# A change to a kernel

A Trainium2 kernel in Tile. Each change is traced through the code before it is run; then its result is given, and at the end why.

## The inputs

From the reference program:

~~~python
D_MODEL = 1024
BATCH = 1
SEQ = 512
DEPTH = 1
N_MIXERS = 2
RMS_EPS = 1e-6
DN_HEAD_DIM = 128
DN_HEADS = D_MODEL // DN_HEAD_DIM
DN_WIDTH = DN_HEADS * DN_HEAD_DIM
DN_CONV = 4
DN_CHUNK = 64
DN_IN = 4 * DN_WIDTH + 2 * DN_HEADS
SWA_HEAD_DIM = 64
SWA_HEADS = D_MODEL // SWA_HEAD_DIM
SWA_KV_HEADS = SWA_HEADS // 8
SWA_GROUP = SWA_HEADS // SWA_KV_HEADS
SWA_QKV = (SWA_HEADS + 2 * SWA_KV_HEADS) * SWA_HEAD_DIM
WINDOW = 128
SWA_BLOCK = WINDOW
NUM_BUCKETS = 32
MAX_DISTANCE = 128
D_FF = 4 * D_MODEL
N_DN_LAYERS = (DEPTH + N_MIXERS - 1) // N_MIXERS
N_SWA_LAYERS = DEPTH // N_MIXERS
NSA_HEADS = 8
NSA_KV_GROUPS = 2
NSA_HPG = NSA_HEADS // NSA_KV_GROUPS
NSA_HEAD_DIM = 64
NSA_WIDTH = NSA_HEADS * NSA_HEAD_DIM
NSA_KV_WIDTH = NSA_KV_GROUPS * NSA_HEAD_DIM
CMP_BLOCK = 32
CMP_STRIDE = 16
CMP_HIDDEN = 128
SLC_BLOCK = 64
SLC_TOPK = 16
WINDOW_2 = 512
N_BRANCH = 3
FORCED_SCORE = 1.0e4
MLA_HEADS = 8
MLA_NOPE_DIM = 64
MLA_ROPE_DIM = 32
MLA_V_DIM = 64
Q_BLOCK = 128
def setup_inputs(seed=0):
    out = dict(first_inputs(seed))
    for name, value in second_inputs(seed + 1).items():
        if name != "x":
            out[name + "_2"] = value
    return out
def setup_inputs(seed=0):
    import zlib
    import numpy as np
    out = dict(_drawn_inputs(seed))
    spreads = {}
    factors = {'norm_mix': 2.87,
     'norm_mlp': 3.322,
     'norm_final': 3.005,
     'dn_norm_w': 4.762,
     'ada_b_2': 8.0,
     'norm_g_2': 8.0,
     'cmp_pos_2': 8.0,
     'cmp_k_w1_2': 7.184,
     'cmp_k_w2_2': 6.742,
     'q_norm_g_2': 8.0,
     'w_q_up_2': 3.256,
     'kv_norm_g_2': 8.0,
     'final_norm_g_2': 2.818}
    for name, (base, spread) in spreads.items():
        noise = np.random.default_rng([zlib.crc32(name.encode()), seed]).standard_normal(out[name].shape)
        drawn = base * np.exp(spread * noise) if base else spread * noise
        out[name] = __import__('jax').numpy.asarray(drawn.astype(out[name].dtype))
    for name, factor in factors.items():
        out[name] = (out[name] * factor).astype(out[name].dtype)
    return out
~~~

## The kernel

This version passes the check below. Parts that the changes do not touch are left out, as marked.

~~~python
import numpy as np
import concourse.bass as bass
from concourse import mybir
F32 = mybir.dt.float32
F32R = mybir.dt.float32r
BF16 = mybir.dt.bfloat16
I32 = mybir.dt.int32
AF = mybir.ActivationFunctionType
OP = mybir.AluOpType
AX = mybir.AxisListType
PSUM = bass.MemoryType.PSUM
DRAM = bass.MemoryType.DRAM
P = 128
S = 512
D = 1024
NT = S // P
KO = D // P
H = 8
FF = 4096
EPS = 1e-6
BIG = 1e30
NB2 = 25
ND2 = 16
NL16 = 5
NRAW = 2
ALL = slice(0, S)
class K:
    def __init__(self, tc, A, ctx):
        self.tc, self.nc, self.A = tc, tc.nc, A
        self.n = 0
        e = ctx.enter_context
        self.cp = e(tc.tile_pool(name="cst", bufs=1))
        self.wp = e(tc.tile_pool(name="wgt", bufs=3))
        self.lp = e(tc.tile_pool(name="l16", bufs=NL16))
        self.bp = e(tc.tile_pool(name="big", bufs=NB2))
        self.pp = e(tc.tile_pool(name="ps", bufs=4, space=PSUM))
        self.dp = e(tc.tile_pool(name="drm", bufs=1, space=DRAM))
# ... lines 38 to 41 left out
    def nm(self, s):
        self.n += 1
        return f"{s}_{self.n}"
    def phase(self, ctx, s):
        self.cp = ctx.enter_context(self.tc.tile_pool(name="c" + s, bufs=1))
        self.sp = ctx.enter_context(self.tc.tile_pool(name="s" + s, bufs=2))
    def const(self, name, shape, dt=F32, src=None, eng=None):
        t = self.cp.tile(list(shape), dt, tag=name, name=name)
        if src is not None:
            (eng or self.nc.sync).dma_start(out=t, in_=src)
        return t
    def b(self, s, shape=(P, 512), dt=F32):
        return self.bp.tile(list(shape), dt, tag="b2", name=self.nm(s))
    def d(self, s, shape=(P, 512), dt=F32):
        return self.bp.tile(list(shape), dt, tag="d2", name=self.nm(s), bufs=ND2)
    def big(self, s, shape, dt=F32):
        return self.lp.tile(list(shape), dt, tag="l16", name=self.nm(s))
    def sm(self, s, shape, bufs=2, dt=F32):
        return self.sp.tile(list(shape), dt, tag=s, name=self.nm(s), bufs=bufs)
    def mm(self, s="mm"):
        return self.pp.tile([P, 512], F32, tag="mm", name=self.nm(s))
    def tp(self, s="tp"):
        return self.pp.tile([P, 512], F32, tag="tp", name=self.nm(s), bufs=2)
    def xp(self, s="xp"):
        return self.pp.tile([P, 512], F32, tag="xp", name=self.nm(s), bufs=2)
    def raw(self, s="wraw"):
        return self.wp.tile([P, 1024], F32, tag="wraw", name=self.nm(s), bufs=NRAW)
    def rows(self, src, eng=None):
        t = [self.b("row") for _ in range(2)]
        for i in range(2):
            (eng or self.nc.gpsimd).dma_start(out=t[i], in_=src[i * 512:(i + 1) * 512].partition_broadcast(P))
        return t
    def unit(self, src):
# ... lines 75 to 78 left out
        hi = self.wp.tile([P, 1024], F32R, tag="whi", name=self.nm("whi"))
        lo = self.wp.tile([P, 1024], F32R, tag="wlo", name=self.nm("wlo"))
        dst = raw[:, :n]
        if len(src.shape) == 3:
            dst = dst.rearrange("p (k n) -> p k n", k=src.shape[1])
        nc.sync.dma_start(out=dst, in_=src)
        nc.scalar.copy(hi[:, :n], raw[:, :n])
        nc.vector.tensor_sub(lo[:, :n], raw[:, :n], hi[:, :n])
        return hi, lo
    def mm3(self, ps, l, r, start, stop):
        nc = self.nc
        nc.tensor.matmul(ps, l[0], r[0], start=start, stop=False)
        nc.tensor.matmul(ps, l[0], r[1], start=False, stop=False)
        nc.tensor.matmul(ps, l[1], r[0], start=False, stop=stop)
    def fm(self, ps, u, hT, ts=ALL):
        for k in range(KO):
            w = slice(k * P, (k + 1) * P)
            self.mm3(ps[:, ts], (u[0][:, w], u[1][:, w]), (hT[0][:, k, ts], hT[1][:, k, ts]), k == 0, k == KO - 1)
    def rstd(self, ss, n, out=None):
        nc, w = self.nc, ss.shape[1]
        t = self.sm("rst", [P, 32], 4)[:, :w]
        nc.gpsimd.tensor_scalar(t, ss, 1.0 / n, EPS, OP.mult, OP.add)
        if out is None:
            out = self.sm("rst2", [P, 32], 4)[:, :w]
        nc.gpsimd.tensor_tensor(out, t, self.mhalf[:, :w], OP.pow)
        return out
    def sq(self, xh, out):
        self.nc.scalar.activation(self.b("sq"), xh, AF.Square, accum_out=out)
    def ss(self, xc):
        t = self.sm("ss", [P, 2], 6)
        for g in range(2):
            self.sq(xc[:, g * 512:(g + 1) * 512], t[:, g:g + 1])
        self.nc.gpsimd.tensor_tensor(t[:, 0:1], t[:, 0:1], t[:, 1:2], OP.add)
        return t[:, 0:1]
# ... lines 113 to 126 left out
def deltanet(g, xd):
# ... lines 128 to 140 left out
    def gated(t, ps):
        nc.scalar.activation(t, ps, AF.Tanh, scale=0.5)
        nc.vector.scalar_tensor_tensor(t, t, 1.0, ps, OP.add, OP.mult)
    def z0(c):
        ps = g.mm("z0")
        for k in range(KO):
            u, o = uz[k // 3], (k % 3) * 272
            l = tuple(t[:, k, c * P:(c + 1) * P] for t in hT)
            g.mm3(ps[:, :272], l, (u[0][:, o:o + 272], u[1][:, o:o + 272]), k == 0, k == KO - 1)
        nc.vector.tensor_copy(ba[:, :, c], ps[:, :2 * H])
        z[c][0] = g.b("z")
        gated(z[c][0][:, 0:256], ps[:, 16:272])
# ... lines 153 to 165 left out
    U = H * NT
    v3 = lambda t: t.rearrange("p (h c) -> p h c", h=H)
    p3 = lambda t: t.rearrange("p (c j) -> p c j", c=NT)
    hs = lambda t, h: t[:, h * NT:(h + 1) * NT]
    sm = lambda s: g.sm(s, [P, U], 1)
    av, bv = ba[:, H:, :], ba[:, :H, :]
    beta = sm("beta")
    y, t0, t1, t2 = sm("gy"), sm("g0"), sm("g1"), sm("g2")
# ... lines 174 to 198 left out
    gcd = g.dp.tile([U, P], F32, name="gcd")
# ... lines 200 to 211 left out
    def decays(h):
        X = g.b("X")
        dl[h], du[h] = g.d("dl"), g.d("du")
        nc.gpsimd.tensor_tensor(p3(X), p3(egr[:, h, :]), hs(gcs, h).unsqueeze(2).to_broadcast([P, NT, P]), OP.subtract)
        mb = lambda m: m[:, None, :].to_broadcast([P, NT, P])
        nc.vector.tensor_tensor(p3(dl[h]), p3(X), mb(maskS), OP.add)
        nc.gpsimd.tensor_tensor(p3(du[h]), p3(X), mb(maskU), OP.subtract)
        nc.scalar.activation(dl[h], dl[h], AF.Exp, scale=-1.0)
        nc.scalar.activation(du[h], du[h], AF.Exp)
        nc.scalar.activation(egr[:, h, :], egr[:, h, :], AF.Exp)
    def conv_silu(col, s):
        u = g.unit(A["w_qkv"][col])
        ps = g.mm(s)
        g.fm(ps, u, hT)
        cv, t = g.b(s), g.b("th")
        nc.scalar.activation(cv, ps, AF.Copy, scale=convw[:, col, 3:4])
        for d in range(1, 4):
            nc.vector.scalar_tensor_tensor(cv[:, d:], ps[:, :S - d], convw[:, col, 3 - d:4 - d], cv[:, d:], OP.mult, OP.add)
        nc.scalar.activation(t, cv, AF.Tanh)
        nc.vector.scalar_tensor_tensor(cv, t, 1.0, cv, OP.add, OP.mult)
        return cv
    def tok(src, s):
        pt = g.tp(s)
        for c in range(NT):
            nc.tensor.transpose(pt[:, c * P:(c + 1) * P], src[:, c * P:(c + 1) * P], g.ident)
        return pt
    def colsq(pt, out):
        for c in range(NT):
            junk = g.sm("csq", [P, P], 2)
            nc.scalar.activation(junk, pt[:, c * P:(c + 1) * P], AF.Square, accum_out=out[:, c:c + 1])
    ssk, ssq, rnk, rnq = sm("ssk"), sm("ssq"), sm("rnk"), sm("rnq")
    s_b, s_l, s_r = sm("s_b"), sm("s_l"), sm("s_r")
    kdec = g.big("kdec", [P, H, S])
    qT, kT = [None] * H, [None] * H
    ldr = g.dp.tile([NT, U, 32, 32], F32, name="ldr")
    def system(h):
        q, k = qT[h], kT[h]
        colsq(tok(q, "qt"), hs(ssq, h))
        pt = tok(k, "kt")
        colsq(pt, hs(ssk, h))
        nc.vector.tensor_tensor(p3(kdec[:, h, :]), p3(pt), hs(e_end, h).unsqueeze(2).to_broadcast([P, NT, P]), OP.mult)
        for ss, rn in ((ssk, rnk), (ssq, rnq)):
            nc.gpsimd.tensor_scalar(hs(ss, h), hs(ss, h), EPS, None, OP.add)
            nc.gpsimd.tensor_tensor(hs(rn, h), hs(ss, h), g.mhalf[:, :NT], OP.pow)
            if ss is ssk:
                nc.gpsimd.tensor_tensor(hs(s_b, h), hs(beta, h), hs(rnk, h), OP.mult)
                nc.gpsimd.tensor_tensor(hs(s_l, h), hs(s_b, h), hs(rnk, h), OP.mult)
        pg, pa = g.xp("G"), g.xp("A")
        for c in range(NT):
            cs = slice(c * P, (c + 1) * P)
# ... lines 262 to 270 left out
        for b in range(NT):
            bs = slice(32 * b, 32 * b + 32)
            nc.scalar.dma_start(out=ldr[b, h * NT:(h + 1) * NT].rearrange("u r c -> r u c"), in_=p3(dl[h])[bs, :, bs])
    for h in range(H + 1):
        if h < H:
            qT[h] = conv_silu(h, "q")
        if h == 0:
            decays(0)
        if h < H:
            kT[h] = conv_silu(8 + h, "k")
        if 0 < h < H:
            decays(h)
        if h > 0:
            system(h - 1)
    nc.vector.scalar_tensor_tensor(s_r, s_l, -1.0, e_gc, OP.mult, OP.mult)
    def zcols(n0, n1, i, o, ks):
        w = n1 - n0
        pz = [g.mm("z") for _ in range(NT)]
        for k in range(KO):
            if k % ks == 0:
                if k:
                    yield
                u = g.unit(A["w_z"][:, k:k + ks, n0:n1])
            uo = (k % ks) * w
            for c in range(NT):
                l = tuple(t[:, k, c * P:(c + 1) * P] for t in hT)
                g.mm3(pz[c][:, :w], l, (u[0][:, uo:uo + w], u[1][:, uo:uo + w]), k == 0, k == KO - 1)
        for c in range(NT):
            if i:
                z[c][1] = g.d("z")
            gated(z[c][i][:, o:o + w], pz[c][:, :w])
    for _ in zcols(0, 256, 0, 256, 4):
        pass
    scr = g.big("scr", [P, 4096])
    BL, X, T32, Ys = (scr[:, i * 1024:(i + 1) * 1024] for i in range(4))
    T64, Y2s = scr[0:64, 0:2048], scr[0:64, 2048:4096]
    TT = g.big("TT", [P, U, P])
    nc.gpsimd.memset(TT.rearrange("p u j -> p (u j)"), 0.0)
    nc.scalar.dma_start(out=BL, in_=ldr.rearrange("b u r c -> (b u) (r c)"))
    nc.gpsimd.memset(X, 0.0)
    nc.gpsimd.memset(X[:, 0:1024:33], 1.0)
    B3, X3 = (t.rearrange("p (r c) -> p r c", r=32) for t in (BL, X))
    zc = zcols(256, 768, 1, 0, 2)
    for j in range(31):
        if j in (2, 9, 16):
            next(zc)
        n, w = 31 - j, j + 1
        t3 = Ys[:, :n * w].rearrange("p (r c) -> p r c", r=n)
        nc.vector.tensor_tensor(t3, B3[:, j + 1:, j:j + 1].to_broadcast([P, n, w]), X3[:, j:j + 1, :w].to_broadcast([P, n, w]), OP.mult)
        nc.vector.tensor_tensor(X3[:, j + 1:, :w], X3[:, j + 1:, :w], t3, OP.subtract)
    xdr = g.dp.tile([NT, U, 32, 32], F32, name="xdr")
    nc.scalar.dma_start(out=xdr.rearrange("b u r c -> (b u) (r c)"), in_=X)
    T3, Y3 = (t.rearrange("p (u c) -> p u c", u=U) for t in (T32, Ys))
    for b in range(NT):
        nc.scalar.dma_start(out=T3[32 * b:32 * b + 32], in_=xdr[b].rearrange("u r c -> r u c"))
    for b in range(NT):
        bs = slice(32 * b, 32 * b + 32)
        nc.vector.transpose(TT[bs, :, bs], T3[bs])
    T64v, Y2v = (t.rearrange("p (u c) -> p u c", u=U) for t in (T64, Y2s))
    nc.gpsimd.memset(T64v[0:32, :, 32:64], 0.0)
    nc.gpsimd.tensor_copy(T64v[0:32, :, 0:32], T3[0:32])
    nc.gpsimd.tensor_copy(T64v[32:64, :, 32:64], T3[32:64])
    Lu = lambda u: dl[u // NT][:, (u % NT) * P:(u % NT + 1) * P]
    def merge32(u0, HB=16):
        us = slice(u0, u0 + HB)
        py = g.xp("Y")
        y3 = py.rearrange("p (u c) -> p u c", u=HB)
        for u in range(HB):
            for m in (0, 64):
                a, b = slice(m, m + 32), slice(m + 32, m + 64)
                nc.tensor.matmul(y3[a, u, :], Lu(u0 + u)[b, a], TT[b, u0 + u, b], start=True, stop=True)
        for m in (0, 64):
            nc.scalar.copy(Y3[m:m + 32, us, :], y3[m:m + 32])
        pc, p0 = g.xp("C"), g.xp("C0")
        c3, q3 = (t.rearrange("p (u c) -> p u c", u=HB) for t in (pc, p0))
        for u in range(HB):
            for m in (0, 64):
                a = slice(m, m + 32)
                nc.tensor.matmul(c3[a, u, :], T3[a, u0 + u, :], Y3[a, u0 + u, :], start=True, stop=True)
            nc.tensor.matmul(q3[32:64, u, :], Y3[0:32, u0 + u, :], T3[0:32, u0 + u, :], start=True, stop=True)
        for m in (0, 64):
            nc.scalar.mul(TT[m:m + 32, us, m + 32:m + 64], c3[m:m + 32], -1.0)
        nc.vector.tensor_scalar(T64v[32:64, us, 0:32], q3[32:64], -1.0, None, OP.mult)
    def merge64(u0, HB=8):
        us = slice(u0, u0 + HB)
        py = g.xp("Y2")
        y3 = py[0:64].rearrange("p (u c) -> p u c", u=HB)
        for u in range(HB):
            nc.tensor.matmul(y3[:, u, :], Lu(u0 + u)[64:128, 0:64], TT[64:128, u0 + u, 64:128], start=True, stop=True)
        nc.scalar.copy(Y2v[:, us, :], y3)
        pc = g.xp("C2")
        c3 = pc[0:64].rearrange("p (u c) -> p u c", u=HB)
        for u in range(HB):
            nc.tensor.matmul(c3[:, u, :], T64v[:, u0 + u, :], Y2v[:, u0 + u, :], start=True, stop=True)
        nc.vector.tensor_scalar(TT[0:64, us, 64:128], c3, -1.0, None, OP.mult)
    for u0 in (0, 16):
        merge32(u0)
    for u0 in range(0, U, 8):
        merge64(u0)
    for _ in zc:
        pass
    vb = g.big("vb", [P, H, S])
    og = [None, None]
    st = [g.d("S") for _ in range(2)]
    sv = lambda h: st[h // 4][:, (h % 4) * P:(h % 4 + 1) * P]
    o2 = {}
    R, V = {}, {}
    def scan_a(c, h):
        cs, u = slice(c * P, (c + 1) * P), h * NT + c
        if c == 0:
            R[c, h] = vb[:, h, cs]
            return
        if h % 4 == 0:
            R[c, -1 - h // 4] = g.d("R")
        r = R[c, h] = R[c, -1 - h // 4][:, (h % 4) * P:(h % 4 + 1) * P]
        pk = g.mm("kS")
        nc.tensor.matmul(pk[:, :P], kT[h][:, cs], sv(h), start=True, stop=True)
        nc.vector.scalar_tensor_tensor(r, pk[:, :P], s_r[:, u:u + 1], vb[:, h, cs], OP.mult, OP.add)
    def scan_b(c, h):
        u = h * NT + c
        if h % 4 == 0:
            V[c, -1 - h // 4] = g.d("V")
        v = V[c, h] = V[c, -1 - h // 4][:, (h % 4) * P:(h % 4 + 1) * P]
        pv = g.mm("V")
        nc.tensor.matmul(pv[:, :P], TT[:, u, :], R[c, h], start=True, stop=True)
        nc.scalar.copy(v, pv[:, :P])
    def scan_c(c, h):
        cs, u = slice(c * P, (c + 1) * P), h * NT + c
        if h == 0:
            o2[c] = [g.b("o") for _ in range(2)] + [g.sm("oss", [P, H], 2)]
        v = V[c, h]
        po = g.xp("o")
        if c:
            nc.tensor.matmul(po[:, :P], qT[h][:, cs], sv(h), start=True, stop=False)
        if c < NT - 1:
            pS = g.mm("dS")
            nc.tensor.matmul(pS[:, :P], kdec[:, h, cs], v, start=True, stop=True)
        nc.tensor.matmul(po[:, :P], du[h][:, cs], v, start=(c == 0), stop=True)
        if c == 0:
            nc.vector.tensor_copy(sv(h), pS[:, :P])
        elif c < NT - 1:
            nc.vector.scalar_tensor_tensor(sv(h), sv(h), e_last[:, u:u + 1], pS[:, :P], OP.mult, OP.add)
        o = o2[c][h // 4][:, (h % 4) * P:(h % 4 + 1) * P]
        nc.vector.tensor_copy(o, po[:, :P])
        junk = g.sm("csq", [P, P], 2)
        nc.scalar.activation(junk, po[:, :P], AF.Square, accum_out=o2[c][2][:, h:h + 1])
    def scan_out(c):
        cs = slice(c * P, (c + 1) * P)
        if og[0] is None:
            og[:] = [g.big(f"og{i}", [P, H, S], F32R) for i in range(2)]
        rq, ss = rnq[:, c::NT], o2[c][2]
        t, rs = g.sm("ot", [P, H], 2), g.sm("ors", [P, H], 2)
        nc.gpsimd.tensor_tensor(t, rq, rq, OP.mult)
        nc.gpsimd.tensor_tensor(t, t, ss, OP.mult)
        nc.gpsimd.tensor_scalar(t, t, 1.0 / (P * P), EPS, OP.mult, OP.add)
        nc.gpsimd.tensor_tensor(rs, t, g.mhalf[:, :H], OP.pow)
        nc.gpsimd.tensor_tensor(rs, rs, rq, OP.mult)
        nc.gpsimd.tensor_scalar(rs, rs, 0.5 * P ** -0.5, None, OP.mult)
        for i in range(2):
            pt = g.tp("oT")
            for j in range(4):
                h, js = 4 * i + j, slice(j * P, (j + 1) * P)
                nc.vector.scalar_tensor_tensor(o2[c][i][:, js], o2[c][i][:, js], rs[:, h:h + 1], z[c][i][:, js], OP.mult, OP.mult)
                nc.tensor.transpose(pt[:, js], o2[c][i][:, js], g.ident)
            hi, lo = (t_[:, 4 * i:4 * i + 4, cs] for t_ in og)
            pv = pt.rearrange("p (h t) -> p h t", h=4)
            nc.scalar.activation(hi, pv, AF.Copy, scale=normw[:, 0:1])
            nc.vector.scalar_tensor_tensor(lo, pv, normw[:, 0:1], hi, OP.mult, OP.subtract)
    seq = [(c, h) for c in range(NT) for h in range(H)]
    def scan_step(i):
        if i < len(seq):
            scan_a(*seq[i])
        if 0 <= i - 1 < len(seq):
            scan_b(*seq[i - 1])
        if 0 <= i - 2 < len(seq):
            c, h = seq[i - 2]
            scan_c(c, h)
            if h == H - 1:
                scan_out(c)
    vs = {}
    for h in range(H + 1):
        if h < H:
            vs[h] = conv_silu(16 + h, "v")
        if h:
            nc.vector.tensor_tensor(p3(vb[:, h - 1, :]), p3(tok(vs.pop(h - 1), "vt")), hs(s_b, h - 1).unsqueeze(2).to_broadcast([P, NT, P]), OP.mult)
            scan_step(h - 1)
    for i in range(H, len(seq) + 2):
        scan_step(i)
    x1 = g.big("x1", [P, NT, D])
    for c in range(NT):
        nc.sync.dma_start(out=x1[:, c, :], in_=xd[c * P:(c + 1) * P, :])
    return x1, lambda evac: tm_gemm(g, A["dn_w_out"], lambda k, c: tuple(t[:, k, c * P:(c + 1) * P] for t in og), KO, evac, tail=3)
def tm_gemm(g, w, lT, nk, evac, k0=0, tail=1):
    for n in range(2):
        ns = slice(n * 512, (n + 1) * 512)
        ps = [g.mm("tm") for _ in range(NT)]
        nu = nk // 2
        last = nu - (tail if n else 1)
        def part(c, i, u):
            for k in (2 * i, 2 * i + 1):
                uo = (k % 2) * 512
                g.mm3(ps[c], lT(k, c), (u[0][:, uo:uo + 512], u[1][:, uo:uo + 512]), k == 0, k == nk - 1)
# ... lines 473 to 477 left out
        for c in range(NT):
            for i, u in enumerate(us):
                part(c, last + i, u)
            evac(c, n, ns, ps[c])
def split(g, src, hi, lo, gain=None):
    nc = g.nc
    if gain is None:
        nc.scalar.copy(hi, src)
        nc.vector.tensor_sub(lo, src, hi)
    else:
        nc.scalar.activation(hi, src, AF.Copy, scale=gain)
        nc.vector.scalar_tensor_tensor(lo, src, gain, hi, OP.mult, OP.subtract)
def mlp(g, x, out_proj, final, fill):
    nc, A = g.nc, g.A
    gain = g.rows(A["norm_mlp"])
    hT = [None, None]
    st = {}
    def evac(c, n, ns, ps):
        nc.vector.tensor_tensor(x[:, c, ns], x[:, c, ns], ps, OP.add)
        if n == 0:
            st[c] = g.sm("ss", [P, 2], 6)
        g.sq(x[:, c, ns], st[c][:, n:n + 1])
        if n == 1:
            if c == 0:
                hT[:] = [g.big(f"hT{i}", [P, KO, S], F32R) for i in range(2)]
            t = st[c]
            nc.gpsimd.tensor_tensor(t[:, 0:1], t[:, 0:1], t[:, 1:2], OP.add)
            g.norm_T(x[:, c, :], g.rstd(t[:, 0:1], D), gain, hT, c)
    out_proj(evac)
    if 'd_x1' in A: nc.sync.dma_start(out=A['d_x1'].rearrange('(c p) d -> p c d', p=P), in_=x)
    NH = FF // P // 2
    for half in range(2):
        hid = []
        def up(f, ps):
            t = g.b("rl")
            nc.scalar.activation(t, ps, AF.Relu)
            nc.vector.tensor_tensor(t, t, t, OP.mult)
            hl = [g.d("hid", dt=F32R), g.b("hid", dt=F32R)]
            split(g, t, *hl)
            hid.append(hl)
            if fill:
                fill.pop(0)()
        f0 = 0
        if half == 0:
            f0 = 3
            us = [g.unit(A["w_up"][f]) for f in range(f0)]
            pss = [g.mm("up") for _ in range(f0)]
            for ts in (slice(0, 256), slice(256, 512)):
                for u, ps in zip(us, pss):
# ... lines 527 to 529 left out
        for f in range(f0, NH):
            u = g.unit(A["w_up"][half * NH + f])
            ps = g.mm("up")
            g.fm(ps, u, hT)
            up(f, ps)
        def evac2(c, n, ns, ps):
            nc.vector.tensor_tensor(x[:, c, ns], x[:, c, ns], ps, OP.add)
            if half:
                final(c, n, ns)
        tm_gemm(g, A["w_down"], lambda k, c: tuple(t[:, c * P:(c + 1) * P] for t in hid[k]), NH, evac2, half * NH, tail=3 if half else 1)
NSA_SC = 0.125
TWO_PI = 2.0 * np.pi
PI_C = [6.28125, 0.0019350051879882812, 3.0199159819880037e-07, 2.0667027991e-13]
MAGIC = 12582912.0
# ... lines 544 to 550 left out
    def start():
        t = g.rows(A["c"])
        for i in range(2):
            th = g.b("th")
            nc.scalar.activation(th, t[i], AF.Tanh, scale=0.5)
            nc.vector.scalar_tensor_tensor(t[i], th, 1.0, t[i], OP.add, OP.mult)
        crs.extend(t)
    part = g.const("modp", [P, 24, 2])
    def piece(i):
        w = g.raw("ada")
        nc.sync.dma_start(out=w, in_=A["ada_w"][i])
        for h in range(2):
            hs = slice(h * 512, (h + 1) * 512)
            nc.vector.scalar_tensor_tensor(w[:, hs], w[:, hs], 0.5, crs[h], OP.mult, OP.mult, accum_out=part[:, i, h:h + 1])
    def finish():
        nc.vector.tensor_tensor(mod, part[:, :, 0], part[:, :, 1], OP.add)
        nc.vector.tensor_tensor(mod, mod, adab, OP.add)
        nc.vector.scalar_tensor_tensor(gn, mod[:, 8:16], 1.0, gn, OP.add, OP.mult)
        rows["shift"], rows["gain"] = row(mod[:, 0:8]), row(gn)
    def row(col):
        out = []
        for h in range(2):
            pg = g.xp("row")
            for j in range(4):
                k = 4 * h + j
                nc.tensor.matmul(pg[:, j * P:(j + 1) * P], col[:, k:k + 1].to_broadcast([P, P]), g.ident, start=True, stop=True)
            t = g.b("row")
            nc.scalar.copy(t, pg)
            out.append(t)
        return out
# ... lines 581 to 584 left out
def rope_tables(g, fill):
# ... lines 586 to 588 left out
    rd = g.dp.tile([P, S], F32, name="rope_d")
# ... lines 590 to 606 left out
        p3 = pt.rearrange("p (c f) -> p c f", c=NT)
# ... lines 608 to 610 left out
    def table(kind):
        out = []
        for r0, w in (((0, 32), (64, 32)), ((32, 16), (96, 16)))[kind]:
            t = g.b("trig")
            for i in range(P // w):
                nc.gpsimd.dma_start(out=t[i * w:(i + 1) * w, :], in_=rd[r0:r0 + w, :])
            out.append(t)
        return out
    return table, tt
def rope(g, a, b, tab, o1, o2, tmp):
    nc = g.nc
    sin, cos = tab
    t1, t2 = tmp
    nc.vector.tensor_tensor(o1, a, cos, OP.mult)
    nc.vector.tensor_tensor(t1, b, sin, OP.mult)
    nc.gpsimd.tensor_tensor(o1, o1, t1, OP.subtract)
    nc.vector.tensor_tensor(o2, b, cos, OP.mult)
    nc.vector.tensor_tensor(t2, a, sin, OP.mult)
    nc.gpsimd.tensor_tensor(o2, o2, t2, OP.add)
def block2(g, x, out):
    nc, A = g.nc, g.A
    fill = []
    G = type("G", (), {})()
# ... lines 634 to 637 left out
    def masks():
        st = [g.b("bfs") for _ in range(2)]
        for i, w in ((0, 512), (1, 256)):
            nc.gpsimd.dma_start(out=st[i][:, :w], in_=A["msk2"][:, i * 512:i * 512 + w])
            nc.vector.tensor_copy(bfc.rearrange("p m j -> p (m j)")[:, i * 512:i * 512 + w], st[i][:, :w])
        G.nf = g.rows(A["norm_final"])
        G.tabN = table(0)
# ... lines 645 to 654 left out
    st = {}
    def final(c, n, ns):
# ... lines 657 to 665 left out
        if c == 0:
            hT.extend(g.big(f"hT{i}", [P, KO, S], F32R) for i in range(2))
        s2 = g.sm("ss2", [P, 2], 4)
        nc.gpsimd.tensor_tensor(s2, t[:, 0:3:2], t[:, 1:4:2], OP.add)
# ... lines 670 to 677 left out
    def rest():
        block2_rest(g, x, out, hT, G, table, tabT, gate_row, identb, caus, bfc, val0, ones, eighth, qng, kvg)
    return fill, final, rest
def block2_rest(g, x, out, hT, G, table, tabT, gate_row, identb, caus, bfc, val0, ones, eighth, qng, kvg):
# ... lines 682 to 685 left out
    ut = [g.unit(A["w_tm"][:, k0:k1, :]) for k0, k1 in ((0, 3), (3, 6), (6, 8))]
    vs, vw = (g.b(s, [P, NT, P]) for s in ("vs", "vw"))
    gl = g.const("gl", [P, NT, 24])
    kr = g.const("kr", [P, NT, 32])
    for c in range(NT):
        ps = g.mm("tm2")
        for k in range(KO):
            u, o = ut[k // 3], (k % 3) * 312
            l = tuple(t[:, k, c * P:(c + 1) * P] for t in hT)
            g.mm3(ps[:, :312], l, (u[0][:, o:o + 312], u[1][:, o:o + 312]), k == 0, k == KO - 1)
        nc.scalar.copy(vs[:, c, :], ps[:, 0:128])
        nc.scalar.copy(vw[:, c, :], ps[:, 128:256])
        nc.vector.tensor_copy(gl[:, c, :], ps[:, 256:280])
# ... lines 699 to 701 left out
    def proj(i, s):
        ps = g.mm(s)
        g.fm(ps, g.unit(A["w_fm"][i]), hT)
        return ps
    def roped(pa, pb, tab, sc=None):
        o, t = [g.b("ro") for _ in range(2)], [g.b("rt") for _ in range(2)]
        rope(g, pa, pb, tab, o[0], o[1], t)
        parts = []
        for v in o:
            hl = [g.b("rp", dt=F32R) for _ in range(2)]
            split(g, v, hl[0], hl[1], sc)
            parts.append(hl)
        return parts
    kst = g.big("kst", [P, 2, 4, S], F32R)
    qst = g.big("qst", [P, H, S], F32R)
    pk = proj(0, "k"), proj(1, "k")
    kp = roped(*pk, tabN)
    for i in range(2):
        kd = g.dp.tile([2, 4, 32, S], F32, name=f"kd{i}")
        for half in range(2):
            nc.scalar.dma_start(out=kd[half].rearrange("i p t -> (i p) t"), in_=kp[half][i].bitcast(F32))
        for r in range(4):
            nc.scalar.dma_start(out=kst[r * 32:r * 32 + 32, i].bitcast(F32), in_=kd[r % 2].rearrange("i p t -> p i t"))
    for gr in range(2):
        pq = proj(2 + 2 * gr, "q"), proj(3 + 2 * gr, "q")
        qp = roped(*pq, tabN, eighth[:, 0:1])
        qd = g.dp.tile([4, 4, 32, S], F32, name=f"qd{gr}")
# ... lines 729 to 732 left out
    kcst, vblk = compressed(g, proj, tabN, fill)
    pcT = [None, None]
    def cmp_soft(gr, c):
        cs = slice(c * P, (c + 1) * P)
        if c == 0:
            pcT[gr] = g.b("pcT")
        pc = pcT[gr]
        ps = g.mm("sc")
        nc.tensor.matmul(ps[:, :P], identb, bfc[:, 2 + c, :], start=True, stop=False, skip_group_check=True)
        for i in range(4):
            h = 4 * gr + i
            for part in range(2):
                nc.tensor.matmul(ps[:, 32 * i:32 * i + 32], qst[:, h, cs], kcst[:, part, gr, :], start=False, stop=(part == 1), skip_group_check=True)
        p3 = ps[:, :P].rearrange("p (h n) -> p h n", h=4)
        m, sm_ = g.sm("cm", [P, 4], 3), g.sm("cs", [P, 4], 3)
        e = g.sm("ce", [P, 4, 32], 3)
        nc.vector.tensor_reduce(m, p3, axis=AX.X, op=OP.max)
        nc.vector.tensor_tensor(e, p3, m.unsqueeze(2).to_broadcast([P, 4, 32]), OP.subtract)
        nc.scalar.activation(e, e, AF.Exp)
        nc.vector.tensor_reduce(sm_, e, axis=AX.X, op=OP.add)
        nc.vector.reciprocal(sm_, sm_)
        gv = gl[:, c, 12 * gr:12 * gr + 12:3]
        if c == 0:
            nc.vector.scalar_tensor_tensor(sm_, sm_, val0[:, 0:1], gv, OP.mult, OP.mult)
        else:
            nc.vector.tensor_tensor(sm_, sm_, gv, OP.mult)
        nc.gpsimd.tensor_tensor(e, e, sm_.unsqueeze(2).to_broadcast([P, 4, 32]), OP.mult)
        pt = g.tp("pcT")
        nc.tensor.transpose(pt[:, :P], e.rearrange("p h n -> p (h n)"), g.ident)
        nc.scalar.copy(pc[:, cs], pt[:, :P])
    mix = [None] * 8
    zs = {}
    def soft(ps, ext, scale, f):
        m = g.sm("mx", [P, 1], 8)
        nc.vector.tensor_reduce(m, ps[:, :ext], axis=AX.X, op=OP.max, negate=True)
        if scale is None:
            scale = 1.0
        else:
            nc.gpsimd.tensor_tensor(m, m, scale, OP.mult)
        p = g.b("p")
        nc.scalar.activation(p[:, :ext], ps[:, :ext], AF.Exp, bias=m, scale=scale, accum_out=f)
        return p
    def pv(ps, vt, c, fs, po, start):
        ext = (c + 1) * P
        pts = []
        for p, f in zip(ps, fs):
            nc.vector.tensor_scalar(p[:, :ext], p[:, :ext], f, None, OP.mult)
        for i, p in enumerate(ps):
            pt = g.tp("pT")
            for kb in range(c + 1):
                nc.tensor.transpose(pt[:, kb * P:(kb + 1) * P], p[:, kb * P:(kb + 1) * P], g.ident)
            t = g.b("pT")
            (nc.scalar.copy if i else nc.vector.tensor_copy)(t[:, :ext], pt[:, :ext])
            pts.append(t)
        for kb in range(c + 1):
            for i, t in enumerate(pts):
                nc.tensor.matmul(po[i], vt(kb, i), t[:, kb * P:(kb + 1) * P], start=start and kb == 0, stop=kb == c, skip_group_check=True)
    def gate_z(i):
        pz = proj(11 + i, "z")
        t = zs[i] = g.b("z2")
        nc.scalar.activation(t, pz, AF.Tanh, scale=0.5)
        nc.vector.scalar_tensor_tensor(t, t, 1.0, pz, OP.add, OP.mult)
    def finish(po, i):
        z = zs.pop(i)
        nc.vector.scalar_tensor_tensor(z, po, 0.5, z, OP.mult, OP.mult)
        if 'd_mix' in A: nc.sync.dma_start(out=A['d_mix'][i], in_=z)
        mix[i] = [g.d("mix", dt=F32R) for _ in range(2)]
        split(g, z, *mix[i])
    acc, keep = {}, {}
    def nsa_s(pr, c):
        gr, ext, cs = pr // 2, (c + 1) * P, slice(c * P, (c + 1) * P)
        f4 = g.sm("f4", [P, 4], 3)
        pl = []
        for i in range(4):
            h, br = 2 * pr + i // 2, i % 2
            ps = g.mm("s")
            for part in range(2):
                nc.tensor.matmul(ps[:, :ext], qst[:, h, cs], kst[:, part, 2 * br + gr, :ext], start=(part == 0), stop=False, skip_group_check=True)
# ... lines 811 to 817 left out
    def nsa_o(pr, c):
        gr, cs = pr // 2, slice(c * P, (c + 1) * P)
        if c == 0:
            acc[pr] = g.xp("oN")
            nc.tensor.matmul(acc[pr], bfc[:, 2 + NT, :], bfc[:, 0:4, :].rearrange("p m j -> p (m j)"), start=True, stop=False, skip_group_check=True)
        po = acc[pr]
        pl, f4 = keep.pop((pr, c))
        for br in range(2):
            vt = (vs, vw)[br]
            pv([pl[br], pl[2 + br]], lambda kb, i: vt[:, kb, gr * 64:gr * 64 + 64], c, [f4[:, 2 * i + br:2 * i + br + 1] for i in range(2)],
               [po[i * 64:i * 64 + 64, cs] for i in range(2)], False)
        if c == NT - 1:
            nc.tensor.matmul(po, vblk[:, gr, pr % 2, :], pcT[gr], start=False, stop=True, skip_group_check=True)
            finish(po, pr)
    for gr in range(2):
        for c in range(NT):
            fill.append(lambda gr=gr, c=c: cmp_soft(gr, c))
        fill.append(lambda gr=gr: gate_z(2 * gr))
        fill.append(lambda gr=gr: gate_z(2 * gr + 1))
    M = mla(g, proj, roped, kr, table, tabT, qng, kvg, ones, soft, pv, finish, identb, caus, fill, gate_z)
    nsa = [(pr, c) for pr in range(4) for c in range(NT)]
    units = [(nsa_s, nsa_o, u) for u in nsa] + [(M.s, M.o, (p, c)) for p in range(4) for c in range(NT)]
    fill_at = spread(fill, len(units), M)
    j = 0
    for i in range(len(units) + 1):
        if i < len(units):
            units[i][0](*units[i][2])
        lim = fill_at[i] if i < len(fill_at) else len(fill)
        while j < lim:
            fill[j]()
# ... lines 848 to 853 left out
    def evac(c, n, ns, ps):
# ... lines 855 to 861 left out
        if n:
            nc.gpsimd.tensor_tensor(t[:, 0:1], t[:, 0:1], t[:, 1:2], OP.add)
            r = g.rstd(t[:, 0:1], D)
            for h in range(2):
                hs = slice(h * 512, h * 512 + 512)
                nc.vector.scalar_tensor_tensor(x[:, c, hs], x[:, c, hs], r, gfin[h], OP.mult, OP.mult)
                nc.sync.dma_start(out=out[c * P:(c + 1) * P, hs], in_=x[:, c, hs])
    tm_gemm(g, A["w_out_2"], lambda k, c: tuple(t[:, c * P:(c + 1) * P] for t in mix[k]), 8, evac, tail=3)
def spread(fill, n, M):
    need = {2: M.n_cmp0, 6: M.n_cmp0 + 2, 10: M.n_cmp1, 14: M.n_cmp1 + 2}
    need.update(M.need)
    out, lo = [], 0
    pts = sorted(need.items())
    for i in range(n):
        nxt = next(((u, v) for u, v in pts if u >= i), (n - 1, len(fill)))
        u, v = nxt
        v = max(v, lo)
        lo = lo + -(-(v - lo) // (u - i + 1))
        out.append(lo)
    return out
def compressed(g, proj, tabN, fill):
# ... lines 883 to 888 left out
    def one(j):
        pk = proj(6 + j, "kc")
        kd = g.b("kcd", [P, 2, 256])
        nc.scalar.copy(kd, pk.rearrange("p (i s) -> p s i", s=2))
        k2 = g.raw("kc2")[:, :768].rearrange("p (g i) -> p g i", g=3)
        nc.gpsimd.memset(k2[:, 2, :], 0.0)
        nc.gpsimd.tensor_copy(k2[:, 2, 0:16], cpos)
        for s in range(2):
            for gr in range(2):
                nc.scalar.dma_start(out=k2[64 * s:64 * s + 64, gr, :], in_=kd[64 * gr:64 * gr + 64, s, :])
        ph = g.mm("hid")
        for l in range(16):
            if l % 8 == 0:
                w1 = g.raw("w1")
                nc.sync.dma_start(out=w1, in_=A["cmp_w1"][j][:, l * P:(l + 8) * P])
            nc.tensor.matmul(ph[:, :93], w1[:, (l % 8) * P:(l % 8 + 1) * P], k2[:, :, l:l + 241:8], start=(l == 0), stop=(l == 15))
        bias = g.sm("hb", [P, 1], 2)
        nc.vector.tensor_copy(bias, ph[:, 62:63])
        hid, th = g.sm("hid", [P, 62], 2), g.sm("hth", [P, 62], 2)
        nc.vector.tensor_scalar(hid, ph[:, :62], bias, 0.5, OP.add, OP.mult)
        nc.scalar.activation(th, hid, AF.Tanh)
        nc.vector.scalar_tensor_tensor(hid, th, 1.0, hid, OP.add, OP.mult)
        po = g.mm("cmpo")
        if j == 0:
            for i in range(2):
                nc.tensor.matmul(po[0:32, 64 * i:64 * i + 62], w2[:, 0, 32 * i:32 * i + 32], hid, start=True, stop=True)
            v = lambda i: po[0:32, 64 * i:64 * i + 62].rearrange("p (g n) -> p g n", g=2)
            o = [g.sm("ko", [32, 2, 32], 2) for _ in range(2)]
            t = [g.sm("kt", [32, 2, 31], 2) for _ in range(2)]
            tab = tuple(tb[0:32, 31:512:16][:, None, :].to_broadcast([32, 2, 31]) for tb in tabN)
            for i in range(2):
                nc.vector.memset(o[i], 0.0)
            rope(g, v(0), v(1), tab, o[0][:, :, 0:31], o[1][:, :, 0:31], t)
            for i in range(2):
                hl = [g.sm("kp", [32, 2, 32], 4, F32R) for _ in range(2)]
                split(g, o[i], hl[0], hl[1])
                for part in range(2):
                    for d in range(2):
                        r = 64 * d + 32 * i
                        nc.scalar.dma_start(out=kcst[r:r + 32, part].bitcast(F32), in_=hl[part].bitcast(F32))
        else:
            for gr in range(2):
                for i in range(4):
                    nc.tensor.matmul(po[32 * i:32 * i + 31, 64 * gr:64 * gr + 64], hid[:, 31 * gr:31 * gr + 31], w2[:, 1, :], start=True, stop=True)
                for i in range(4):
                    nc.scalar.copy(vblk[32 * i:32 * i + 31, gr, i // 2, (i % 2) * 64:(i % 2) * 64 + 64], po[32 * i:32 * i + 31, 64 * gr:64 * gr + 64])
    fill.append(lambda: one(0))
    fill.append(lambda: one(1))
    return kcst, vblk
def mla(g, proj, roped, kr, table, tabT, qng, kvg, ones, soft, pv, finish, identb, caus, fill, gate_z):
    nc, A = g.nc, g.A
    M = type("M", (), {})()
# ... lines 941 to 943 left out
    def latent_q(i):
        ps = proj(8 + i, "cq")
        sq[i] = g.b("cqs")
        nc.scalar.activation(sq[i], ps, AF.Square)
        cq[i] = [g.b("cq", dt=F32R) for _ in range(2)]
        split(g, ps, cq[i][0], cq[i][1], qng[:, i:i + 1])
        if i == 0:
            return
        pr = g.tp("ssq")
        for c in range(NT):
            for j in range(2):
# ... lines 955 to 959 left out
    def latent_kv():
        ps = proj(10, "ckv")
        s_, raw = g.b("cqs"), g.b("ckr")
        nc.scalar.activation(s_, ps, AF.Square)
        nc.scalar.activation(raw, ps, AF.Copy, scale=kvg[:, 0:1])
        pr = g.tp("ssk")
        for c in range(NT):
            nc.tensor.matmul(pr[:, c:c + 1], s_[:, c * P:(c + 1) * P], ones, start=True, stop=True)
        ssk = g.sm("mss", [P, NT], 2)
        nc.vector.tensor_copy(ssk, pr[:, 0:NT])
        rk = g.rstd(ssk, 128)
        pr = g.tp("rkb")
        for c in range(NT):
            nc.tensor.matmul(pr[:, c * P:(c + 1) * P], rk[:, c:c + 1].to_broadcast([P, P]), g.ident, start=True, stop=True)
        nc.vector.tensor_tensor(raw, raw, pr, OP.mult)
        ck.extend(g.b("ckv", dt=F32R) for _ in range(2))
        split(g, raw, ck[0], ck[1])
    def rope_key():
        o = g.b("kro", [P, NT, 4, 32])
        t1, t2 = (g.sm("krt", [P, NT, 16], 2) for _ in range(2))
        k1, k2 = kr[:, :, 0:16], kr[:, :, 16:32]
        sn, cn = tabT[:, 0], tabT[:, 1]
        for dst, a, b, op in ((0, k1, k2, OP.subtract), (16, k2, k1, OP.add)):
            nc.vector.tensor_tensor(t1, a, cn, OP.mult)
            nc.vector.tensor_tensor(t2, b, sn, OP.mult)
            nc.vector.tensor_tensor(o[:, :, 0, dst:dst + 16], t1, t2, op)
        hi = g.sm("krh", [P, NT, 32], 1, F32R)
        nc.vector.tensor_copy(hi, o[:, :, 0, :])
        nc.vector.tensor_sub(o[:, :, 2, :], o[:, :, 0, :], hi)
        nc.vector.tensor_copy(o[:, :, 3, :], o[:, :, 2, :])
        nc.vector.tensor_copy(o[:, :, 0, :], hi.bitcast(F32))
        nc.vector.tensor_copy(o[:, :, 1, :], hi.bitcast(F32))
        pt = g.tp("krT")
        for c in range(NT):
            nc.tensor.transpose(pt[:, c * P:(c + 1) * P], o[:, c].rearrange("p r f -> p (r f)"), g.ident)
        T["krs"] = g.b("krs", dt=F32R)
        nc.scalar.copy(T["krs"], pt)
    def q_rope():
        T["tab"] = table(1)
        T["wq"] = []
        for i in range(2):
            u = g.unit(A["w_q_up"][:, i, 0:256])
            T["wq"].append(u)
        pp = []
        for j in range(2):
            ps = g.mm("qup")
            for k in range(2):
                u = T["wq"][k]
                g.mm3(ps, (u[0][:, j * P:(j + 1) * P], u[1][:, j * P:(j + 1) * P]), cq[k], k == 0, k == 1)
            pp.append(ps)
        T["qrs"] = qrs = g.big("qrs", [P, H, S], F32R)
        qp = roped(*pp, T["tab"])
        qd = g.dp.tile([2, 2, H, 16, S], F32, name="qrd")
        for i in range(2):
            for half in range(2):
                nc.scalar.dma_start(out=qd[i, half].rearrange("h p t -> (h p) t"), in_=qp[half][i].bitcast(F32))
                for rep in range(2):
                    r = 64 * rep + 32 * i + 16 * half
                    nc.scalar.dma_start(out=qrs[r:r + 16].bitcast(F32), in_=qd[i, half].rearrange("h p t -> p h t"))
    def values():
        uk = g.unit(A["w_kv_up"][:, 512:])
        T["vm"] = [g.b("vm") for _ in range(NT)]
        for c in range(NT):
            ps = g.mm("vm")
            g.mm3(ps, tuple(t[:, c * P:(c + 1) * P] for t in ck), (uk[0][:, :512], uk[1][:, :512]), True, True)
            nc.scalar.copy(T["vm"][c], ps)
    def prep(p):
        uq = g.unit(A["w_q_up"][:, :, 256 + p * P:384 + p * P])
        ps = g.mm("qup")
        for k in range(2):
            g.mm3(ps, (uq[0][:, k * P:(k + 1) * P], uq[1][:, k * P:(k + 1) * P]), cq[k], k == 0, k == 1)
        hl = [g.b("qn", dt=F32R) for _ in range(2)]
        split(g, ps, hl[0], hl[1])
        uk = g.unit(A["w_kv_up"][:, p * P:(p + 1) * P])
        ps = g.mm("kn")
        g.mm3(ps, (uk[0][:, :P], uk[1][:, :P]), ck, True, True)
        kl = [g.b("kn", dt=F32R) for _ in range(2)]
        split(g, ps, kl[0], kl[1])
        T["st", p] = pst = g.big("pst", [P, 6, S], F32R)
        for hh in range(2):
            hs = slice(64 * hh, 64 * hh + 64)
            for d in range(2):
                ds = slice(64 * d, 64 * d + 64)
                for i, src in enumerate((hl[d], kl[0], kl[1])):
                    nc.scalar.dma_start(out=pst[ds, 3 * hh + i, :].bitcast(F32), in_=src[hs].bitcast(F32))
    keep, acc = {}, {}
    def s(p, c):
        ext, cs = (c + 1) * P, slice(c * P, (c + 1) * P)
        f2 = g.sm("f2", [P, 2], 3)
        pst, qrs, krs = T["st", p], T["qrs"], T["krs"]
        pl = []
        for hh in range(2):
            ps = g.mm("s")
            q, k1, k2 = (pst[:, 3 * hh + i, :] for i in range(3))
            nc.tensor.matmul(ps[:, :ext], q[:, cs], k1[:, :ext], start=True, stop=False, skip_group_check=True)
# ... lines 1055 to 1060 left out
    def o(p, c):
        cs = slice(c * P, (c + 1) * P)
        if c == 0:
            acc[p] = g.xp("oM")
        po, (pl, f2) = acc[p], keep.pop((p, c))
        vm = T["vm"]
        pv(pl, lambda kb, i: vm[kb][:, (2 * p + i) * 64:(2 * p + i) * 64 + 64], c, [f2[:, i:i + 1] for i in range(2)],
           [po[i * 64:i * 64 + 64, cs] for i in range(2)], True)
        if c == NT - 1:
            finish(po, 4 + p)
# ... lines 1071 to 1080 left out
def fm_pack(w):
    k, n = w.shape
    return np.ascontiguousarray(w.reshape(k // P, P, n // P, P).transpose(2, 1, 0, 3)).reshape(n // P, P, k)
def tm_pack(w):
    k, n = w.shape
    return np.ascontiguousarray(w.reshape(k // P, P, n).transpose(1, 0, 2))
def col_pack(v):
    return np.ascontiguousarray(v.reshape(-1, P).T)
def pack(I):
    I = {k: np.asarray(v) for k, v in I.items()}
# ... lines 1091 to 1128 left out
    q, kc, vc, ks, vs, kw, vw, gl, zn, cq, ckv, kr, zm = (w[:, off[m]:off[m + 1]] for m in range(13))
# ... lines 1130 to 1146 left out
def body(tc, A):
    from contextlib import ExitStack
    with ExitStack() as ctx:
        g = K(tc, A, ctx)
        with ExitStack() as c1:
            g.phase(c1, "1")
            x, out_proj = deltanet(g, A["x"])
        with ExitStack() as c2:
            g.phase(c2, "2")
            fill, final, rest = block2(g, x, A["out"])
            mlp(g, x, out_proj, final, fill)
            rest()
def kernel(**inputs):
# ... lines 1160 to 1164 left out
    for name, a in pack(inputs).items():
        arrays[f"in_{name}_dram"] = a
        A[name] = nc.dram_tensor(f"in_{name}_dram", a.shape, mybir.dt.from_np(a.dtype), kind="ExternalInput").ap()
    A["out"] = nc.dram_tensor("out_0_dram", (S, D), F32, kind="ExternalOutput").ap()
# ... lines 1169 to 1173 left out
~~~

## The check

Each version is built for the chip and then run in the instruction-level simulator with its race detector on. The run must end, and the outputs must be finite and agree with the reference within bounds. A version can fail by a data race, a semaphore race, a deadlock, NaN or inf, wrong values, a read of memory that it has not written, or a refusal by the build. The simulator fills memory that was never written with NaN and refuses most reads of bytes that still belong to an earlier tile. Tile gives a tile its slot at its first write; tiles of one tag take their slots in the order in which the code first writes them, while other ready work may be reordered; a deadlock over slots is found when the kernel is built. The race detector takes semaphore waits and drains, with what follows from them, as order. Queue order serves between TensorE's matmuls and transposes, except in the row-tile case below; on another engine it does not order a compute instruction's write after an earlier compute instruction's read, whatever the distance. It also counts as data races, when nothing orders them, two engines on one PSUM bank and 32-partition quadrant, reads included; two matmuls from different row tiles of one tiling mode into one bank and quadrant; and two Pool instructions in which different Q7 cores both read or both write the same 16 partitions, the cores being counted from each operand's start partition. A wait on an engine's compute instruction covers its earlier compute instructions. Most reads of SBUF or PSUM bytes last written under another tensor's name are refused, padding included.

## Change 1, to the kernel above

~~~diff
--- before.py
+++ after.py
@@ -19,7 +19,7 @@
 FF = 4096
 EPS = 1e-6
 BIG = 1e30
-NB2 = 25
+NB2 = 28
 ND2 = 16
 NL16 = 5
 NRAW = 2
@@ -310,10 +310,17 @@
     nc.gpsimd.memset(X, 0.0)
     nc.gpsimd.memset(X[:, 0:1024:33], 1.0)
     B3, X3 = (t.rearrange("p (r c) -> p r c", r=32) for t in (BL, X))
-    zc = zcols(256, 768, 1, 0, 2)
+    vb, vs = [None] * H, {}
+    def values(h):
+        if h < H:
+            vs[h] = conv_silu(16 + h, "v")
+        if h:
+            vb[h - 1] = g.b("vb")
+            nc.vector.tensor_tensor(p3(vb[h - 1]), p3(tok(vs.pop(h - 1), "vt")), hs(s_b, h - 1).unsqueeze(2).to_broadcast([P, NT, P]), OP.mult)
+    NV = 6
     for j in range(31):
-        if j in (2, 9, 16):
-            next(zc)
+        if j % 5 == 1 and j // 5 < NV:
+            values(j // 5)
         n, w = 31 - j, j + 1
         t3 = Ys[:, :n * w].rearrange("p (r c) -> p r c", r=n)
         nc.vector.tensor_tensor(t3, B3[:, j + 1:, j:j + 1].to_broadcast([P, n, w]), X3[:, j:j + 1, :w].to_broadcast([P, n, w]), OP.mult)
@@ -367,37 +374,29 @@
         merge32(u0)
     for u0 in range(0, U, 8):
         merge64(u0)
-    for _ in zc:
-        pass
-    vb = g.big("vb", [P, H, S])
     og = [None, None]
-    st = [g.d("S") for _ in range(2)]
-    sv = lambda h: st[h // 4][:, (h % 4) * P:(h % 4 + 1) * P]
-    o2 = {}
-    R, V = {}, {}
+    sc = g.big("sc", [P, H, S])
+    sv = lambda h: sc[:, h // 4, (h % 4) * P:(h % 4 + 1) * P]
+    o2, R, V = {}, {}, {}
     def scan_a(c, h):
         cs, u = slice(c * P, (c + 1) * P), h * NT + c
         if c == 0:
-            R[c, h] = vb[:, h, cs]
+            R[c, h] = vb[h][:, cs]
             return
-        if h % 4 == 0:
-            R[c, -1 - h // 4] = g.d("R")
-        r = R[c, h] = R[c, -1 - h // 4][:, (h % 4) * P:(h % 4 + 1) * P]
+        r = R[c, h] = sc[:, 2 + h // 4, (h % 4) * P:(h % 4 + 1) * P]
         pk = g.mm("kS")
         nc.tensor.matmul(pk[:, :P], kT[h][:, cs], sv(h), start=True, stop=True)
-        nc.vector.scalar_tensor_tensor(r, pk[:, :P], s_r[:, u:u + 1], vb[:, h, cs], OP.mult, OP.add)
+        nc.vector.scalar_tensor_tensor(r, pk[:, :P], s_r[:, u:u + 1], vb[h][:, cs], OP.mult, OP.add)
     def scan_b(c, h):
         u = h * NT + c
-        if h % 4 == 0:
-            V[c, -1 - h // 4] = g.d("V")
-        v = V[c, h] = V[c, -1 - h // 4][:, (h % 4) * P:(h % 4 + 1) * P]
+        v = V[c, h] = sc[:, 4 + h // 4, (h % 4) * P:(h % 4 + 1) * P]
         pv = g.mm("V")
         nc.tensor.matmul(pv[:, :P], TT[:, u, :], R[c, h], start=True, stop=True)
         nc.scalar.copy(v, pv[:, :P])
     def scan_c(c, h):
         cs, u = slice(c * P, (c + 1) * P), h * NT + c
         if h == 0:
-            o2[c] = [g.b("o") for _ in range(2)] + [g.sm("oss", [P, H], 2)]
+            o2[c] = [sc[:, 6 + i, :] if c % 2 else g.d("o") for i in range(2)] + [g.sm("oss", [P, H], 2)]
         v = V[c, h]
         po = g.xp("o")
         if c:
@@ -447,14 +446,15 @@
             scan_c(c, h)
             if h == H - 1:
                 scan_out(c)
-    vs = {}
-    for h in range(H + 1):
-        if h < H:
-            vs[h] = conv_silu(16 + h, "v")
-        if h:
-            nc.vector.tensor_tensor(p3(vb[:, h - 1, :]), p3(tok(vs.pop(h - 1), "vt")), hs(s_b, h - 1).unsqueeze(2).to_broadcast([P, NT, P]), OP.mult)
-            scan_step(h - 1)
-    for i in range(H, len(seq) + 2):
+    for h in range(NV, H + 1):
+        values(h)
+    zc = zcols(256, 768, 1, 0, 2)
+    for i in range(len(seq) + 2):
+        if i in (0, 2, 4):
+            next(zc)
+        if i == 6:
+            for _ in zc:
+                pass
         scan_step(i)
     x1 = g.big("x1", [P, NT, D])
     for c in range(NT):
@@ -745,7 +745,7 @@
                 nc.tensor.matmul(ps[:, 32 * i:32 * i + 32], qst[:, h, cs], kcst[:, part, gr, :], start=False, stop=(part == 1), skip_group_check=True)
         p3 = ps[:, :P].rearrange("p (h n) -> p h n", h=4)
         m, sm_ = g.sm("cm", [P, 4], 3), g.sm("cs", [P, 4], 3)
-        e = g.sm("ce", [P, 4, 32], 3)
+        e = g.b("ce", [P, 4, 32])
         nc.vector.tensor_reduce(m, p3, axis=AX.X, op=OP.max)
         nc.vector.tensor_tensor(e, p3, m.unsqueeze(2).to_broadcast([P, 4, 32]), OP.subtract)
         nc.scalar.activation(e, e, AF.Exp)
@@ -904,7 +904,8 @@
             nc.tensor.matmul(ph[:, :93], w1[:, (l % 8) * P:(l % 8 + 1) * P], k2[:, :, l:l + 241:8], start=(l == 0), stop=(l == 15))
         bias = g.sm("hb", [P, 1], 2)
         nc.vector.tensor_copy(bias, ph[:, 62:63])
-        hid, th = g.sm("hid", [P, 62], 2), g.sm("hth", [P, 62], 2)
+        ht = g.b("hid")
+        hid, th = ht[:, 0:62], ht[:, 64:126]
         nc.vector.tensor_scalar(hid, ph[:, :62], bias, 0.5, OP.add, OP.mult)
         nc.scalar.activation(th, hid, AF.Tanh)
         nc.vector.scalar_tensor_tensor(hid, th, 1.0, hid, OP.add, OP.mult)
@@ -913,14 +914,16 @@
             for i in range(2):
                 nc.tensor.matmul(po[0:32, 64 * i:64 * i + 62], w2[:, 0, 32 * i:32 * i + 32], hid, start=True, stop=True)
             v = lambda i: po[0:32, 64 * i:64 * i + 62].rearrange("p (g n) -> p g n", g=2)
-            o = [g.sm("ko", [32, 2, 32], 2) for _ in range(2)]
-            t = [g.sm("kt", [32, 2, 31], 2) for _ in range(2)]
+            kw = g.b("ko")
+            o = [kw[0:32, i * 64:i * 64 + 64].rearrange("p (g n) -> p g n", g=2) for i in range(2)]
+            t = [kw[0:32, 128 + i * 64:190 + i * 64].rearrange("p (g n) -> p g n", g=2) for i in range(2)]
+            kr_ = g.b("kp", dt=F32R)
             tab = tuple(tb[0:32, 31:512:16][:, None, :].to_broadcast([32, 2, 31]) for tb in tabN)
             for i in range(2):
                 nc.vector.memset(o[i], 0.0)
             rope(g, v(0), v(1), tab, o[0][:, :, 0:31], o[1][:, :, 0:31], t)
             for i in range(2):
-                hl = [g.sm("kp", [32, 2, 32], 4, F32R) for _ in range(2)]
+                hl = [kr_[0:32, (2 * i + m) * 64:(2 * i + m) * 64 + 64].rearrange("p (g n) -> p g n", g=2) for m in range(2)]
                 split(g, o[i], hl[0], hl[1])
                 for part in range(2):
                     for d in range(2):
@@ -976,14 +979,15 @@
         split(g, raw, ck[0], ck[1])
     def rope_key():
         o = g.b("kro", [P, NT, 4, 32])
-        t1, t2 = (g.sm("krt", [P, NT, 16], 2) for _ in range(2))
+        kt = g.b("krt")
+        t1, t2 = (kt[:, i * 64:i * 64 + 64].rearrange("p (c f) -> p c f", c=NT) for i in range(2))
         k1, k2 = kr[:, :, 0:16], kr[:, :, 16:32]
         sn, cn = tabT[:, 0], tabT[:, 1]
         for dst, a, b, op in ((0, k1, k2, OP.subtract), (16, k2, k1, OP.add)):
             nc.vector.tensor_tensor(t1, a, cn, OP.mult)
             nc.vector.tensor_tensor(t2, b, sn, OP.mult)
             nc.vector.tensor_tensor(o[:, :, 0, dst:dst + 16], t1, t2, op)
-        hi = g.sm("krh", [P, NT, 32], 1, F32R)
+        hi = g.b("krh", [P, NT, 32], F32R)
         nc.vector.tensor_copy(hi, o[:, :, 0, :])
         nc.vector.tensor_sub(o[:, :, 2, :], o[:, :, 0, :], hi)
         nc.vector.tensor_copy(o[:, :, 3, :], o[:, :, 2, :])
~~~

### Trace

1. The hunks, in order.
 - `NB2` goes from 25 to 28: tag `b2` gains three 2 KiB slots.
 - In the solve loop, `next(zc)` is replaced by `values(h)`. It runs `conv_silu(16 + h, "v")` (tags `mm`, `b2`, weights), and `vb` becomes eight `b2` tiles instead of one `l16` tile.
 - After the merges, the drain of `zc` goes. `sc` (`l16`) replaces `vb`; rows 0-1 hold the state, 2-3 R, 4-5 V, 6-7 o for odd c. For even c, o is `g.d("o")`.
 - The scan loop now holds `zc = zcols(256, 768, 1, 0, 2)`, advanced at i = 0, 2, 4 and finished at i = 6.
 - `ce`, `hid`, `hth`, `ko`, `kt`, `kp`, `krt` and `krh` move from small tags to `b2` tiles.

2. Space. Growth is 3 x 2048 = 6144 bytes. The small tags removed in phase 2 are ce 3 x 512, hid and hth 4 x 248, ko 2 x 256, kt 2 x 248, kp 4 x 256, krt 2 x 256 and krh 512, which is 5584 bytes before padding. Phase 2 thus grows by about half a KiB. Phase 1 grows by 6 KiB. The printed large pools come to 56 + 32 + 80 + 24 + 8 = 200 KiB, and the Trainium skill's SBUF page puts usable space at about 208 KiB. The constants and some phase 1 buffers are in left-out lines, so the total cannot be formed; this stays an open, minor risk.

3. Tag `b2` in `values`. Held at this point: qT 8, kT 8, `z[c][0]` 4, so 20. Trip h = 0 adds cv and th: 22. Trip h = 3 holds vb0..1, vs2, cv3, th3: 25. At h = 7 the holders are 20 + vb0..5 (6) + vs6 + cv7 = 28, and th7 is the next first write. Can th7 get a slot? vs6 is read only by the transposes in `tok`, which write a `tp` PSUM tile and do not depend on vb6, so they can run early and free it. th7 takes that slot, ends with cv7's last product, and vb6 takes it next. cv7 frees after its transposes, and vb7 brings the count to 28. This fits exactly.

4. Tag `l16`. `scr` ends with the last `merge64`, so `sc` can take its slot; its first write is V in `scan_b`. `hT` is read last by `zcols` at i = 6, and `og` is first written in `scan_out(0)` at i = 9, so `og` can follow it. No cycle here.

5. Are `sc` reads preceded by writes? For c = 0, R is `vb[h][:, cs]` and no state is read. `sv(h)` is written by `tensor_copy(sv(h), pS[:, :P])` at c = 0, and first read by `scan_a(1, h)`. For (1, 0), i = 8, while `scan_c(0, 0)` was i = 2. Row 2 + h // 4 is written before `scan_b` reads it one step later. Rows 6-7 are written piecewise by `tensor_copy(o, ...)` before `scan_out`. Reuse across c stays inside one tile, whose accesses are tracked. These reads are all covered.

6. Tag `mm` (4 PSUM buffers) around `zc`. At i = 0, `pz = [g.mm("z") for _ in range(NT)]` makes four tiles. With ks = 2 the generator runs k = 0, 1, writing all four banks with `start`, and yields at k = 2. All four `mm` slots are now held. Their release needs the last read, which is `gated(z[c][i][:, o:o + w], pz[c][:, :w])` after k = 7.
 The printed resumptions are: i = 2 does k = 2, 3; i = 4 does k = 4, 5; i = 6 does k = 6, 7 and then `gated`.

7. What asks for `mm` in between? i = 0: `scan_a(0, 0)` returns early with no `mm`. i = 1: `scan_b(0, 0)` does `pv = g.mm("V")` and a matmul into it. That needs a fifth slot, so it waits until pz[0] is released. Could the later pz matmuls run first? They write tiles that already have slots, their units use other tags, and ready work may be moved ahead. So the wait for a slot alone is not yet a cycle: k = 2..7 can all be pulled forward.

8. Can `gated` for c = 0 also be pulled forward? It first writes `z[c][1] = g.d("z")`, tag `d2`. The first writes of `d2` in code order after the decays must be listed. At i = 2, `scan_c(0, 0)` creates `o2[0]` with `g.d("o")`, and `nc.vector.tensor_copy(o, po[:, :P])` first writes its tile 0. The four z tiles are first written at i = 6, later in the code. Tiles of one tag are first written in code order, so the Tanh into `z[0][1]` stands behind that copy into o.

9. What does that copy need? `po` for c = 0 comes from the matmul of `du[0]` with `v = V[0, 0]`. `v` comes from `nc.scalar.copy(v, pv[:, :P])`. `pv` comes from the matmul that waits for an `mm` slot. The chain closes:
 - V's matmul waits for pz[0] to be released;
 - pz[0] waits for `gated` on `z[0][1]`;
 - `z[0][1]` waits, by `d2` order, for the first write of o;
 - o waits for po, v and pv.
 Does a free `d2` slot help? The eight `dl` slots are free after the merges, but the obstacle is the order of first writes, not a shortage. `pS = g.mm("dS")` at i = 2 likewise queues behind V. No other reader releases any pz bank, since all four `gated` calls sit at i = 6 and all write `d2` tiles.

10. Did the earlier placement have this? There, `zc` was spread over the solve, and the code between used `xp` PSUM tiles with no `mm` and no new `d2` first write; the drain preceded `st` and the scan. Moving the generator creates both conditions.

11. Remaining `d2` count: du 8, z 4, o for c = 0 and c = 2, making 16. This would fit. The phase 2 slices: `ht` 0:62 and 64:126; `kw` 0:128 and 128:190, 192:254; `kr_` up to 256; `kt` 0:64 and 64:128. None overlaps, each read part is written first, and starts stay at partition 0. `krh` and `ce` are ordinary whole tiles.

12. Weighing. The slot cycle in step 9 rests on printed lines and exists on every schedule, and a deadlock over slots is found when the kernel is built. The only competitor that could come first is the unsummed space of step 2, for which no printed line shows an overflow. The forecast is a deadlock at build over the `mm` and `d2` slots.

Verdict before the run: it deadlocks (chance of passing: 6 in 100).

### Result

The version deadlocked.

~~~text
DeadlockException: Deadlock detected!
Tile ot_539_2895 (needed by I-2897, InstTensorTensor from kernel.py::422) is waiting for a slot of tag 'ot' of pool 's1' (bufs=2); all of that tag's slots are held by ot_447_2591, ot_492_2742.
Tile row_578_3078 (needed by I-3080, InstDMACopy from kernel.py::72) is waiting for a slot of tag 'b2' of pool 'big' (bufs=28); all of that tag's slots are held by k_105_563, k_132_703, k_159_843, k_186_983, k_213_1123, k_240_1263, k_267_1403, k_93_485, q_126_664, q_153_804, q_180_944, q_207_1084, q_234_1224, q_261_1364, q_84_437, q_99_524, vb_320_1743, vb_328_1799, vb_336_1855, vb_344_1911, vb_352_1967, vb_375_2293, vb_383_2339, vb_385_2346, z_35_194, z_46_251, z_57_308, z_59_337.
Tile whi_594_3177 (needed by I-3180, InstTensorCopy from kernel.py::85) is waiting for a slot of tag 'whi' of pool 'wgt' (bufs=3); all of that tag's slots are held by whi_585_3087, whi_588_3117, whi_591_3147.
Tile wraw_611_3256 (needed by I-3259, InstDMACopy from kernel.py::84) is waiting for a slot of tag 'wraw' of pool 'wgt' (bufs=2); all of that tag's slots are held by wraw_593_3176, wraw_608_3226.
Tile V_394_2387 (needed by I-2388, InstMatmult from kernel.py::394) is waiting for a slot of tag 'mm' of pool 'ps' (bufs=4); all of that tag's slots are held by z_387_2353, z_388_2354, z_389_2355, z_390_2356.
If the tiles on a line above must be live at the same time, raise bufs= for their tag or give some of them another tag.
  line 1173, in kernel: with _tile.TileContext(nc) as tc:
~~~

## Trying a fix

Step 9 found this cycle. Its blocked V matmul is `V_394_2387`, needed by I-2388, waiting for tag `mm` with bufs=4; the four pz banks are its holders `z_387_2353`, `z_388_2354`, `z_389_2355` and `z_390_2356`. All four must be evacuated before the first `scan_b`.

~~~diff
--- before.py
+++ after.py
@@ -449,11 +449,7 @@
     for h in range(NV, H + 1):
         values(h)
-    zc = zcols(256, 768, 1, 0, 2)
+    for _ in zcols(256, 768, 1, 0, 2):
+        pass
     for i in range(len(seq) + 2):
-        if i in (0, 2, 4):
-            next(zc)
-        if i == 6:
-            for _ in zc:
-                pass
         scan_step(i)
     x1 = g.big("x1", [P, NT, D])
~~~

All four `gated` calls now precede the first scan write, so the `z` tiles come first in `d2` and release `mm` before V asks. The `d2` count stays 8 + 4 + 4 = 16, and `og` can still follow `hT`. The message shows all eight `vb` tiles placed. The remaining risk is a second fault in phase 2, where several small tiles moved to `b2` among left-out lines; passing is more likely than not. Chance of passing: 73 in 100.

The patched version passed the check.

The pass confirms that the cycle is gone and that phase 2 hid no second fault in the check; the patched version was not run on a chip. The patch cures the fault but gives up advancing `zcols` between scan steps. "All four must be evacuated before the first `scan_b`" is too strong: with V and dS for c = 0 off `mm`, the o copy could precede `gated`. No other printed place needs mending.

## Why change 1 failed

Two stated rules decide it together: a tile takes its slot at its first write, and tiles of one tag are first written in code order. So ready z matmuls may run ahead, but a `gated` call may not pass the earlier first write of o in `d2`, even with slots of that tag free. Before the change, the drain stood ahead of the scan's `mm` requests and `d2` tiles.

On a chip. The build stops while the instructions are being ordered, so no program exists and nothing reaches a chip.

The trace in hindsight. The forecast of the trace was right, and steps 6 to 9 decided it.

The message supports step 7: units named after those of `zcols` (`whi_585` and later) hold the weight slots, so the `zcols` units had been used and released, and its `gated` calls remained.

It also supports step 3: the `b2` list counts 8 q, 8 k, 4 z and 8 vb, 28 in all, so the values phase got through its slots. The pass of the patched version, with the same pool sizes, closes the open space doubt of step 2, which could not be summed because constants and phase 1 buffers are left out.

To carry over. When a generator that holds every slot of a tag across its yields is moved among other work, list each request for that tag before its drain, and check whether the releasing instruction waits, through data, a slot or the order of first writes in any tag, for one of those requests.
